# A change to a kernel

A Trainium2 kernel in Tile. Each change is traced through the code before it is run; then its result is given, and at the end why.

## The inputs

From the reference program:

~~~python
D_MODEL = 1024
BATCH = 1
SEQ = 1024
DEPTH = 1
MEM_LEN = 256
SSM_WIDTH = D_MODEL // 2
SSM_GROUP = 16
SSM_GROUPS = SSM_WIDTH // SSM_GROUP
SSM_STATE = 64
SSM_LOG_STEP_MIN = math.log(1e-3)
SSM_LOG_STEP_MAX = math.log(1e-1)
GLA_WIDTH = D_MODEL - SSM_WIDTH
GLA_HEADS = 4
GLA_DV = GLA_WIDTH // GLA_HEADS
GLA_DK = GLA_DV // 2
GLA_KEY_WIDTH = GLA_HEADS * GLA_DK
GLA_GATE_RANK = 16
GLA_TAU = 16.0
GLA_CHUNK = 16
MIX_WIDTH = SSM_WIDTH + GLA_WIDTH
IN_COLS = SSM_WIDTH + 2 * GLA_KEY_WIDTH + 2 * GLA_WIDTH + GLA_GATE_RANK
MEM_HEADS = 4
MEM_HEAD_DIM = D_MODEL // MEM_HEADS
D_FF = 4 * D_MODEL
DN_ALPHA = (2.0 * DEPTH) ** 0.25
DN_BETA = (8.0 * DEPTH) ** -0.25
LN_EPS = 1e-5
kernel_name = "hybrid_s5_gla_memxattn_deepnorm"
~~~

The reference program's inputs, by name, type and shape:

~~~text
x: float32 [1, 1024, 1024]
mem: float32 [1, 256, 1024]
emb_ln_g: float32 [1024]
emb_ln_b: float32 [1024]
mem_ln_g: float32 [1024]
mem_ln_b: float32 [1024]
w_in: float32 [1, 1024, 2064]
ssm_lam_re: float32 [1, 32, 64]
ssm_lam_im: float32 [1, 32, 64]
ssm_log_step: float32 [1, 32]
ssm_b_re: float32 [1, 32, 64, 16]
ssm_b_im: float32 [1, 32, 64, 16]
ssm_c_re: float32 [1, 32, 16, 64]
ssm_c_im: float32 [1, 32, 16, 64]
ssm_d: float32 [1, 32, 16]
w_glu: float32 [1, 512, 512]
b_glu: float32 [1, 512]
w_gate_up: float32 [1, 16, 256]
b_gate: float32 [1, 256]
gla_norm_g: float32 [1, 512]
w_out: float32 [1, 1024, 1024]
ln1_g: float32 [1, 1024]
ln1_b: float32 [1, 1024]
w_mq: float32 [1, 1024, 1024]
w_mkv: float32 [1, 1024, 2048]
w_mo: float32 [1, 1024, 1024]
ln2_g: float32 [1, 1024]
ln2_b: float32 [1, 1024]
w_ff1: float32 [1, 1024, 4096]
w_ff2: float32 [1, 4096, 1024]
ln3_g: float32 [1, 1024]
ln3_b: float32 [1, 1024]
~~~

## The kernel

This version passes the check below. Parts that the changes do not touch are left out, as marked.

~~~python
from contextlib import ExitStack, contextmanager
import concourse.bass as bass
import concourse.tile as tile
from concourse import mybir
from concourse._compat import with_exitstack
F32 = mybir.dt.float32
F32R = mybir.dt.float32r
I32 = mybir.dt.int32
U8 = mybir.dt.uint8
AF = mybir.ActivationFunctionType
ALU = mybir.AluOpType
AX = mybir.AxisListType
PSUM = bass.MemoryType.PSUM
DRAM = bass.MemoryType.DRAM
P = 128
D = 1024
SEQ = 1024
NT = SEQ // P
MEM = 256
NG = 32
NJ = NG // 2
SH = 16
T = 8
EPS = 1e-5
ALPHA = 2.0 ** 0.25
TAU = 16.0
LEVELS = (1, 2, 4, 8, 16, 32, 64)
MAGIC = 12582912.0
FP = 30
FA = 2.6
FB = 4
FT = 4
LIGHT = 191
MT = 64
ML = 15
GE = 2.6
GA = 8.0
MW = 3
MV0 = 3
MO0 = 2
MWR = 4
MWU = 7
MQK = 3
MVV = 11
MW1 = 3
MV1 = 3
MO1 = 3
MQ0 = 255
ON = 206
MWA = 15
LAGO = 3
MWS = 11
MW0 = 13
MD = 255
MU1 = 89
LEADU = 4
EDGE = 8
RE = 160
OE = 16
PP = 0
# ... lines 61 to 68 left out
TE = 1
CM = 255
GLN = 53
KE = 32
GD = (0,)
GB = 5.0
GC = 15
# ... lines 76 to 84 left out
):
    nc = tc.nc
    V = nc.vector
    A = nc.scalar
    G = nc.gpsimd
    PE = nc.tensor
# ... lines 91 to 93 left out
    NGRP = 16
    dram = ctx.enter_context(tc.tile_pool(name="dram", bufs=1, space=DRAM))
    h0_d = dram.tile([SEQ, D], F32, name="h0_d")
    u_d = dram.tile([512, T, P], F32, name="u_d")
    y_d = dram.tile([512, T, P], F32, name="y_d")
    gk_d = dram.tile([P, 2, SEQ], F32, name="gk_d")
    v_d = dram.tile([SEQ, 512], F32, name="v_d")
    sr_d = dram.tile([SEQ, 512], F32, name="sr_d")
    a_d = dram.tile([D, D], F32, name="a_d")
    vw_d = dram.tile([D, D], F32, name="vw_d")
    g_d = dram.tile([7, NGRP, P, 512], F32, name="g_d")
    p1_d = dram.tile([EDGE, P, 512], F32, name="p1_d")
    taps_d = dram.tile([NJ // 2, SH, 2, 2, 2 * P], F32, name="taps_d")
    const = ctx.enter_context(tc.tile_pool(name="const", bufs=1))
    small = ctx.enter_context(tc.tile_pool(name="small", bufs=4))
    rowp = ctx.enter_context(tc.tile_pool(name="rowp", bufs=1))
    rawp = ctx.enter_context(tc.tile_pool(name="rawp", bufs=4))
    wp = ctx.enter_context(tc.tile_pool(name="wp", bufs=5))
    arena = ctx.enter_context(tc.tile_pool(name="arena", bufs=9))
    stage = ctx.enter_context(tc.tile_pool(name="stage", bufs=2))
    psp = ctx.enter_context(tc.tile_pool(name="psp", bufs=2, space=PSUM))
    def slot(name, shape, dtype=F32):
        return arena.tile(shape, dtype, tag="s", name=name)
    def bank(tag="d", shape=(P, 512)):
        return psp.tile(list(shape), F32, tag=tag, bufs={"d": 3, "s": 3, "g": 2}[tag], name="ps_" + tag)
    def traced(e):
        return next(i for i in reversed(nc.cur_bb.bb.instructions) if i.engine == e.engine)
    @contextmanager
    def behind(*ins):
        with ExitStack() as z:
            for i in ins or (traced(V),):
                z.enter_context(tc.issue_after(i))
            yield
    def ts(e, o, i, s1, s2=None, op0=ALU.mult, op1=None):
        if s2 is None:
            e.tensor_scalar(out=o, in0=i, scalar1=s1, scalar2=None, op0=op0)
        else:
            e.tensor_scalar(out=o, in0=i, scalar1=s1, scalar2=s2, op0=op0, op1=op1)
    def tt(e, o, a, b, op):
        e.tensor_tensor(out=o, in0=a, in1=b, op=op)
    def stt(e, o, a, s, b, op0, op1):
        e.scalar_tensor_tensor(out=o, in0=a, scalar=s, in1=b, op0=op0, op1=op1)
    def act(o, i, f=AF.Copy, **kw):
        A.activation(out=o, in_=i, func=f, **kw)
    def split(hi, lo, src, scale=None, e=nc.vector):
        if scale is None:
            act(hi, src)
            tt(e, lo, src, hi.bitcast(F32), ALU.subtract)
        else:
            act(hi, src, scale=scale)
            stt(V, lo, src, scale, hi.bitcast(F32), ALU.mult, ALU.subtract)
    P3 = ((0, 0), (0, 1), (1, 0))
    def mm3(o, lhs, rhs, first, last, more=False):
        for n, (i, j) in enumerate(P3):
            PE.matmul(o, lhs(i), rhs(j), start=first and n == 0, stop=last and n == 2, skip_group_check=more)
    def rsqrt1(y, v, eps, t):
        vh, w = t[:, 0:1], t[:, 1:2]
        ts(V, vh, v, eps, -0.5, ALU.add, ALU.mult)
        ts(V, y.bitcast(I32), vh.bitcast(I32), -0.5, 1597463007.0 - 2.0 ** 30 - 2.0 ** 22, ALU.mult, ALU.add)
        for _ in range(3):
            stt(V, w, y, vh, y, ALU.mult, ALU.mult)
            stt(V, y, w, 1.5, y, ALU.add, ALU.mult)
    def rsqrt_n(y, v, eps, t):
        n = y.shape[1]
        vh, w = t[:, 0:n], t[:, n:2 * n]
        ts(V, vh, v, eps, -0.5, ALU.add, ALU.mult)
        ts(V, y.bitcast(I32), vh.bitcast(I32), -0.5, 1597463007.0 - 2.0 ** 30 - 2.0 ** 22, ALU.mult, ALU.add)
        for _ in range(3):
            tt(V, w, y, y, ALU.mult)
            tt(V, w, w, vh, ALU.mult)
            stt(V, y, w, 1.5, y, ALU.add, ALU.mult)
    ident = const.tile([P, P], F32, name="ident")
    G.memset(ident, 0.0)
    G.affine_select(out=ident, in_=ident, compare_op=ALU.not_equal, fill=1.0, base=0,
                    pattern=[[-1, P]], channel_multiplier=1)
    def eng(bits, i):
        return V if bits >> i & 1 else G
    def weight(src, shape, e=nc.vector, hl=None):
        raw = rawp.tile(shape, F32, tag="raw", name="raw")
        nc.sync.dma_start(out=raw, in_=src)
        if hl is None:
            hl = wp.tile([P, 2] + list(shape[1:]), F32R, tag="w", name="hl")
        split(hl[:, 0], hl[:, 1], raw, e=e)
        return hl
    def wcols(src, k0, c0, e=nc.vector, hl=None):
        return weight(src[k0 * P:(k0 + 2) * P, c0:c0 + 512].rearrange("(k p) n -> p k n", p=P), [P, 2, 512], e, hl)
    def ln_rows(g, b):
        r = rowp.tile([P, 2, D], F32, tag="row", name="row")
        for i, v in enumerate((g, b)):
            if len(v.shape) == 1:
                v = v.rearrange("(o n) -> o n", o=1)
            nc.sync.dma_start(out=r[:, i, :], in_=v.to_broadcast([P, D]))
        return r
    def norm_stats(xt, st=None):
        mv = small.tile([P, 2], F32, tag="mv", name="mv")
        tq = small.tile([P, 4], F32, tag="tq", name="tq")
        half_done = st is not None
        if not half_done:
            st = small.tile([P, 2, 6], F32, tag="st", name="st")
        for i in range(1 if half_done else 0, 2):
            V.bn_stats(out=st[:, i, :], in_=xt[:, i * 512:(i + 1) * 512])
        V.bn_aggr(out=mv, in_=st)
        rsqrt1(tq[:, 0:1], mv[:, 1:2], EPS, tq[:, 1:3])
        return mv, tq
    def layer_norm(xt, rows, light=False, st=None, alone=False):
        mv, tq = norm_stats(xt, st)
        lo_, hi_ = slice(0, 512), slice(512, D)
        if alone:
            stt(V, xt, xt, mv[:, 0:1], rows[:, 0, :], ALU.subtract, ALU.mult)
            stt(V, xt, xt, tq[:, 0:1], rows[:, 1, :], ALU.mult, ALU.add)
            return
        if light:
            stt(V, xt[:, lo_], xt[:, lo_], mv[:, 0:1], rows[:, 0, lo_], ALU.subtract, ALU.mult)
            stt(V, tq[:, 3:4], mv[:, 0:1], -1.0, tq[:, 0:1], ALU.mult, ALU.mult)
            act(xt[:, hi_], xt[:, hi_], AF.Identity, scale=tq[:, 0:1], bias=tq[:, 3:4])
            tt(G, xt[:, hi_], xt[:, hi_], rows[:, 0, hi_], ALU.mult)
        else:
            stt(V, xt, xt, mv[:, 0:1], rows[:, 0, :], ALU.subtract, ALU.mult)
            act(xt[:, hi_], xt[:, hi_], scale=tq[:, 0:1])
        stt(V, xt[:, lo_], xt[:, lo_], tq[:, 0:1], rows[:, 1, lo_], ALU.mult, ALU.add)
        tt(G, xt[:, hi_], xt[:, hi_], rows[:, 1, hi_], ALU.add)
    def transposes(src_ap, dst):
        for b in range(2):
            pt = bank("s", (P, 4, P))
            for j in range(4):
                PE.transpose(pt[:, j, :], src_ap(4 * b + j), ident)
            hi, lo = dst(b)
            split(hi, lo, pt)
    act(small.tile([P, 1], F32, tag="sm2", name="a0"), ident[:, 0:1], AF.Tanh)
    mrow = slot("mrow", [P, 4, D])
    mnT = slot("mnT", [P, 2, 8, MEM], F32R)
    prm_s = slot("prm", [P, 4096])
    gbr = mrow[0:16, 0, 0:P]
    gb = mrow[:, 0, P:P + 16]
    for mt in range(2):
        nc.sync.dma_start(out=mrow[:, 2 + mt, :], in_=mem[mt * P:(mt + 1) * P, :])
    for i, v in enumerate((mem_ln_g, mem_ln_b)):
        nc.scalar.dma_start(out=gbr[8 * i:8 * i + 8, :], in_=v.rearrange("(k p) -> k p", p=P))
    gps = bank("g")
# ... lines 233 to 237 left out
        mv, tq = norm_stats(xm)
# ... lines 239 to 254 left out
    lst = const.tile([P, 2], F32, name="lst")
# ... lines 256 to 259 left out
    G.tensor_copy(out=pm[64:80, :].rearrange("j (g p) -> j g p", g=2),
                  in_=lst[64:80, :].unsqueeze(2).to_broadcast([16, 2, 64]))
# ... lines 262 to 266 left out
    def h0(k, hl):
        return h0T[k // 4][hl][:, k % 4, :]
    class Filler:
        def __init__(self, *streams):
            self.streams = list(streams)
        def __iter__(self):
            for z in self.streams:
                yield from z
        def run(self, us=1e9):
            while us > 0 and self.streams:
                c = next(self.streams[0], None)
                if c is None:
                    self.streams.pop(0)
                else:
                    us -= c
    def alternate(*streams):
        streams = [(iter(z), n) for z, n in streams]
        while streams:
            for z in list(streams):
                for _ in range(z[1]):
                    c = next(z[0], None)
                    if c is None:
                        streams.remove(z)
                        break
                    yield c
    def mem_w(c0):
        bits = {0: MW, D: MV0}.get(c0, MV1 if c0 >= D else MW1)
        return [weight(w_mkv[kk * 512:(kk + 1) * 512, c0:c0 + 256].rearrange("(k p) n -> p k n", p=P), [P, 4, 256],
                       eng(bits, kk))
                for kk in range(2)]
    def mem_proj(ws):
        ps = bank("d", (P, 2, MEM))
        for dk in range(2):
            for k in range(8):
                mm3(ps[:, dk, :], lambda i: ws[k // 4][:, i, k % 4, dk * P:(dk + 1) * P],
                    lambda j: mnT[:, j, k, :], k == 0, k == 7)
            yield 2.6
        o = stage.tile([P, 2, 2, MEM], F32R, tag="kv", bufs=1, name="kvT")
        split(o[:, 0], o[:, 1], ps)
        return o
    def mem_load(h):
        ws = mem_w(h * 256)
        raws = []
        for ch in range(2):
            raw = rawp.tile([P, 4, 256], F32, tag="raw", name="wq")
            nc.sync.dma_start(out=raw, in_=w_mq[ch * 512:(ch + 1) * 512, h * 256:(h + 1) * 256]
                              .rearrange("(k p) n -> p k n", p=P))
            raws.append(raw)
        return ws, raws
    def mem_wqT(raw, tag):
        wq = wp.tile([P, 2, 2, 512], F32R, tag="w", name="wqT")
        for dk in range(2):
            ps = bank(tag, (P, 4, P))
            for ck in range(4):
                PE.transpose(ps[:, ck, :], raw[:, ck, dk * P:(dk + 1) * P], ident)
            split(wq[:, 0, dk, :], wq[:, 1, dk, :], ps.rearrange("p a c -> p (a c)"))
        return wq
    def mem_stream(heads, tag, room=None):
        nxt = mem_load(heads[0])
        yield 0
        for h in heads:
# ... lines 328 to 334 left out
            for r0 in range(0, D, 256):
# ... lines 336 to 341 left out
                st = stage.tile([P, 2, MEM], F32, tag="rt", bufs=3, name="ast")
# ... lines 343 to 352 left out
            for n in range(2):
                for mt in range(2):
# ... lines 355 to 359 left out
                    st = (prm_s[:, z:z + 512] if room is not None and z
                          else stage.tile([P, 512], F32, tag="rt", bufs=3, name="vst"))
# ... lines 362 to 365 left out
    def z_block(w, tok, t, epi):
        po = bank()
        for k in range(8):
            mm3(po, lambda i: tok(h0(k, i), t), lambda j: w[k // 2][:, j, k % 2, :], k == 0, k == 7)
        epi(t, po)
    def z_tm(w, tok, epi):
        for t in range(NT):
            z_block(w, tok, t, epi)
    def tok_block(ap, t):
        return ap[:, t * P:(t + 1) * P]
    def tok_stride(ap, t):
        return ap.rearrange("p (c t) -> p t c", t=T)[:, t, :]
    def load_x(tk):
        nc.sync.dma_start(out=xs[tk // 4][:, tk % 4, :], in_=x[tk * P:(tk + 1) * P, :])
# ... lines 380 to 382 left out
    for tk in range(4):
        load_x(tk)
    fill.run(F2)
    rows = ln_rows(emb_ln_g, emb_ln_b)
    fill.run(F3)
    h0T = [[slot(f"h0T{kh}{hl}", [P, 4, SEQ], F32R) for hl in range(2)] for kh in range(2)]
    fill.run()
    wr = [wcols(w_in, 2 * kp, 1536, eng(MWR, kp)) for kp in range(4)]
    xs.append(slot("xs1", [P, 4, D]))
    ng = prm_s[:, 2944:3456]
    nc.sync.dma_start(out=ng, in_=gla_norm_g.to_broadcast([P, 512]))
    act(ng, ng, scale=0.5)
    srs = []
    def r_epi(t, po):
        th_ = stage.tile([P, 512], F32, tag="rt", bufs=3, name="rt")
        act(th_, po, AF.Tanh, scale=0.5)
        if srs:
            srs.pop()()
        stt(V, th_, th_, 1.0, po, ALU.add, ALU.mult)
        tt(eng(RE, t), th_, th_, ng, ALU.mult)
        srs.append(lambda: nc.scalar.dma_start(out=sr_d[t * P:(t + 1) * P, :], in_=th_))
    def embed(tk):
        xt = xs[tk // 4][:, tk % 4, :]
        layer_norm(xt, rows, LIGHT >> tk & 1)
        transposes(lambda k: xt[:, k * P:(k + 1) * P],
                   lambda b: tuple(h0T[b][hl][:, :, tk * P:(tk + 1) * P] for hl in range(2)))
        nc.scalar.dma_start(out=h0_d[tk * P:(tk + 1) * P, :], in_=xt)
    bglu = const.tile([P, 4], F32, name="bglu")
    bgate = const.tile([P, 2], F32, name="bgate")
    for tk in range(3):
        embed(tk)
        load_x(tk + 4)
        if tk == PP:
            pps = bank("g")
            PE.transpose(pps[:, 0:P], pm, ident)
            act(prm_s[:, 0:96], pps[:, 0:96])
            act(bglu, pps[:, 96:100], scale=0.5)
            act(bgate, pps[:, 100:102])
            cps = bank("g", (P, 2, 4, 64))
            for ri in range(2):
                for i in range(4):
                    for g in range(2):
                        PE.matmul(cps[64 * g:64 * g + 64, ri, i, :], cn[:, ri, i, :],
                                  ident.rearrange("p (j g h) -> p g j h", g=2, h=SH)[:, g], start=True, stop=True)
            act(prm_s[:, 2432:2944], cps.rearrange("p r i n -> p (r i n)"))
        if tk:
            z_block(wr, tok_block, tk - 1, r_epi)
    scr = prm_s[:, 0:1024].rearrange("p (a j) -> p a j", j=NJ)
    scr_n = [0]
    def pt(n=1):
        i = scr_n[0]
        scr_n[0] += n
        return scr[:, i, :] if n == 1 else scr[:, i:i + n, :]
    e = V
    prm = pt(6)
    lr, li, ls = prm[:, 0, :], prm[:, 2, :], prm[:, 4, :]
    cst = prm_s[:, 2432:2944]
    for tk in range(3, NT):
        embed(tk)
# ... lines 442 to 450 left out
    wg = stage.tile([P, 8, 32], F32R, tag="cn", bufs=1, name="wg")
# ... lines 452 to 464 left out
    def gate(th, a):
        po = bank("s")
        PE.matmul(po, wup[a], glr[th], start=True, stop=True)
        t1, t2 = (stage.tile([P, 512], F32, tag="rt", bufs=3, name="gst") for _ in range(2))
        act(t1, po, AF.Abs, bias=bgate[:, a:a + 1])
        act(t1, t1, AF.Exp, scale=-1.0)
        act(t1, t1, AF.Ln, bias=1.0)
        ts(V, t2, po, bgate[:, a:a + 1], 0.0, ALU.add, ALU.min)
        tt(V, t2, t2, t1, ALU.subtract)
        nc.sync.dma_start(out=gk_d[:, a, th * 512:(th + 1) * 512], in_=t2)
    gates = [(th, a) for th in range(2) for a in range(2)]
    par = rowp.tile([P, 2352], F32, tag="row", name="par")
    par_n = [0]
    def keep(*dims):
        n = 1
        for d in dims:
            n *= d
        o = par_n[0]
        par_n[0] += n
        names = "abcd"[:len(dims)]
        return par[:, o:o + n].rearrange("p (" + " ".join(names) + ") -> p " + " ".join(names),
                                         **dict(zip(names, dims)))
# ... lines 487 to 496 left out
    def exp_parts(z):
# ... lines 498 to 501 left out
        ts(e, n, n, MAGIC, op0=ALU.subtract)
# ... lines 503 to 512 left out
        return ex, ex1
    def cmul(e, o_re, o_im, a_re, a_im, b_re, b_im, t):
        tt(e, o_re, a_re, b_re, ALU.mult)
        tt(e, t, a_im, b_im, ALU.mult)
        tt(e, o_re, o_re, t, ALU.subtract)
        tt(e, o_im, a_re, b_im, ALU.mult)
        tt(e, t, a_im, b_re, ALU.mult)
        tt(e, o_im, o_im, t, ALU.add)
# ... lines 521 to 524 left out
    mag, mag1 = exp_parts(zre)
    kk, hh, x2, sn, cm1, cs = (pt() for _ in range(6))
    ts(e, kk, zim, 0.15915494309189535, MAGIC, ALU.mult, ALU.add)
    ts(e, kk, kk, MAGIC, op0=ALU.subtract)
    src = zim
    for c in (6.28125, 0.0019350051879882812, 3.0199159819e-07):
        stt(e, hh, kk, -c, src, ALU.mult, ALU.add)
        src = hh
    ts(e, hh, hh, 0.5)
    tt(e, x2, hh, hh, ALU.mult)
    f = [1.0]
    for i in range(1, 18):
        f.append(f[-1] * i)
    ts(e, sn, x2, -1.0 / f[15])
    for i, sg in ((13, 1), (11, -1), (9, 1), (7, -1), (5, 1), (3, -1)):
        stt(e, sn, sn, sg / f[i], x2, ALU.add, ALU.mult)
    stt(e, sn, sn, 1.0, hh, ALU.add, ALU.mult)
    ts(e, cs, x2, 1.0 / f[16])
    for i, sg in ((14, -1), (12, 1), (10, -1), (8, 1), (6, -1), (4, 1), (2, -1)):
        stt(e, cs, cs, sg / f[i], x2, ALU.add, ALU.mult)
    ts(e, cs, cs, 1.0, op0=ALU.add)
    stt(e, cm1, sn, -2.0, sn, ALU.mult, ALU.mult)
    stt(e, sn, sn, 2.0, cs, ALU.mult, ALU.mult)
    ts(e, cs, cm1, 1.0, op0=ALU.add)
    pw = keep(2, 9, NJ)
    tw = pt(4)
    G.memset(pw[:, 0, 0, :], 1.0)
    G.memset(pw[:, 1, 0, :], 0.0)
    tt(e, pw[:, 0, 1, :], mag, cs, ALU.mult)
    tt(e, pw[:, 1, 1, :], mag, sn, ALU.mult)
    n = 1
    while n < 8:
        bc = [pw[:, r, n, :].unsqueeze(1).to_broadcast([P, n, NJ]) for r in range(2)]
        cmul(e, pw[:, 0, n + 1:2 * n + 1, :], pw[:, 1, n + 1:2 * n + 1, :],
             pw[:, 0, 1:n + 1, :], pw[:, 1, 1:n + 1, :], bc[0], bc[1], tw[:, 0:n, :])
        n *= 2
    m8 = keep(NJ)
    tt(e, m8, mag, mag, ALU.mult)
    tt(e, m8, m8, m8, ALU.mult)
    tt(e, m8, m8, m8, ALU.mult)
    pr, pi_ = cs, sn
    for i in range(3):
        o = (pt(), pt())
        cmul(e, o[0], o[1], pr, pi_, pr, pi_, tw[:, 0, :])
        pr, pi_ = o
    E0 = keep(2, 16, NJ)
    E1 = keep(2, 8, NJ)
    te = pt(8)
    for Et, cnt in ((E0, 16), (E1, 8)):
        G.memset(Et[:, 0, 0, :], 1.0)
        G.memset(Et[:, 1, 0, :], 0.0)
        n = 1
        while n < cnt:
            bc = [z.unsqueeze(1).to_broadcast([P, n, NJ]) for z in (pr, pi_)]
            cmul(e, Et[:, 0, n:2 * n, :], Et[:, 1, n:2 * n, :], Et[:, 0, 0:n, :], Et[:, 1, 0:n, :],
                 bc[0], bc[1], te[:, 0:n, :])
            o = (pt(), pt())
            cmul(e, o[0], o[1], pr, pi_, pr, pi_, tw[:, 0, :])
            pr, pi_ = o
            n *= 2
    order = ExitStack()
    order.enter_context(behind(split_u))
    nre, den, fre, fim = (pt() for _ in range(4))
    tt(e, nre, mag1, cs, ALU.mult)
    tt(e, nre, nre, cm1, ALU.add)
    tt(e, den, lr, lr, ALU.mult)
    tt(e, fre, li, li, ALU.mult)
    tt(e, den, den, fre, ALU.add)
    V.reciprocal(den, den)
    aim = pw[:, 1, 1, :]
    tt(e, fre, nre, lr, ALU.mult)
    tt(e, hh, aim, li, ALU.mult)
    tt(e, fre, fre, hh, ALU.add)
    tt(e, fre, fre, den, ALU.mult)
    tt(e, fim, aim, lr, ALU.mult)
    tt(e, hh, nre, li, ALU.mult)
    tt(e, fim, fim, hh, ALU.subtract)
    tt(e, fim, fim, den, ALU.mult)
    Bb = keep(2, NJ, SH)
    b2 = prm_s[:, 1024:1792].rearrange("p (r j h) -> p r j h", r=3, j=NJ)
    for ri, b in enumerate((ssm_b_re, ssm_b_im)):
        nc.sync.dma_start(out=b2[:, ri], in_=b[0].rearrange("(j g) p h -> (g p) j h", g=2))
    cmul(G, Bb[:, 0], Bb[:, 1], b2[:, 0], b2[:, 1], fre.unsqueeze(2).to_broadcast([P, NJ, SH]),
         fim.unsqueeze(2).to_broadcast([P, NJ, SH]), b2[:, 2])
    mask = const.tile([P, 5, 64], U8, name="mask")
    mk = prm_s[:, 0:5 * P].rearrange("p (a t) -> p a t", a=5)
    ii, jj, xf, gt, ge = (mk[:, i, :] for i in range(5))
    ii, jj = ii.bitcast(I32), jj.bitcast(I32)
    G.iota(ii, pattern=[[1, P]], base=0, channel_multiplier=0)
    G.iota(jj, pattern=[[0, P]], base=0, channel_multiplier=1)
    tt(V, gt, ii, jj, ALU.is_gt)
    tt(V, ii, ii, jj, ALU.bitwise_xor)
    tt(V, xf, ii, gt, ALU.mult)
    def right(ap, s, two):
        return ap.rearrange("p (n w s) -> p n w s", w=2, s=s)[:, :, two, :]
    for li, s in enumerate(LEVELS[:5]):
        ts(V, ge, xf, float(s), op0=ALU.is_ge)
        stt(V, mask[:, li, :].rearrange("p (n s) -> p n s", s=s), right(xf, s, 1), float(2 * s),
            right(ge, s, 1), ALU.is_lt, ALU.mult)
    NB = 2
    class Batch:
        def __init__(self, bt):
            self.bt = bt
            sa = slot("s5", [P, 4096])
            def region(o, pat, **kw):
                n = 1
                for v in kw.values():
                    n *= v
                return sa[:, o:o + n].rearrange(pat, **kw)
            self.uT = region(0, "p (g c) -> p g c", g=2 * NB, c=P)
            self.Mt = region(512, "p (g j n) -> p g j n", j=NB, g=2, n=P)
            self.Wt = region(1024, "p (r j n) -> p r j n", r=2, j=NB, n=P)
            self.wtmp = region(1536, "p (r j n) -> p r j n", r=2, j=NB, n=P)
            self.S = region(1024, "p (r j c) -> p r j c", r=2, j=NB, c=P)
            self.rot = region(2048, "p (r j c) -> p r j c", r=2, j=NB, c=P)
            self.rs = region(2560, "p (r j c) -> p r j c", r=2, j=NB, c=P)
            self.Vt = region(3072, "p (r j t h) -> p r j t h", r=2, j=NB, t=9, h=SH)
            self.tmp = region(3648, "p (j c) -> p j c", j=NB, c=P)
            self.tmp9 = region(0, "p (r j t h) -> p r j t h", r=2, j=NB, t=9, h=SH)
    rows2 = [slice(0, 64), slice(64, 128)]
    def s5_t0(b):
        j0 = b.bt * NB
        js = slice(j0, j0 + NB)
        def outer(e, o, w, a, m, shape, signs):
            shape = [P] + shape
            for r in range(2):
                for q in range(2):
                    tt(e, (o, w)[r][:, q], a(q ^ r).to_broadcast(shape), m(r).to_broadcast(shape), ALU.mult)
            for q in range(2):
                if signs[q]:
                    tt(e, o[:, q], o[:, q], w[:, q], signs[q])
                else:
                    stt(e, o[:, q], o[:, q], -1.0, w[:, q], ALU.mult, ALU.subtract)
        outer(V, b.Vt, b.tmp9, lambda q: C2[:, q, js, :].unsqueeze(2),
              lambda r: pw[:, r, :, js].rearrange("p t j -> p j t").unsqueeze(3), [NB, 9, SH], (ALU.subtract, None))
        w_, t_ = (z.rearrange("p r j (t h) -> p r j t h", t=T) for z in (b.wtmp, b.rs))
        outer(V, w_, t_, lambda q: Bb[:, q, js, :].unsqueeze(2),
              lambda r: pw[:, r, 0:8, js].rearrange("p t j -> p j t")[:, :, ::-1].unsqueeze(3), [NB, T, SH],
              (ALU.subtract, ALU.add))
        w_, t_ = (z.rearrange("p r j (a b) -> p r j a b", a=8) for z in (b.rot, b.S))
        outer(eng(CM, b.bt), w_, t_, lambda q: E0[:, q, :, js].rearrange("p a j -> p j a").unsqueeze(2),
              lambda r: E1[:, r, :, js].rearrange("p a j -> p j a").unsqueeze(3), [NB, 8, 16], (ALU.subtract, ALU.add))
    def s5_t1(b):
        wps = bank("g", (P, 2 * NB, P))
        for r in range(2):
            for j in range(NB):
                PE.transpose(wps[:, r * NB + j, :], b.wtmp[:, r, j, :], ident)
        act(b.Wt.rearrange("p r j n -> p (r j n)"), wps.rearrange("p a n -> p (a n)"))
    def s5_t2(b):
        j0 = b.bt * NB
        taps = b.rs.rearrange("p r j c -> p (r j c)").rearrange("p (j n) -> p j n", j=NB)
        G.memset(taps[0:80, :, 0:P], 0.0)
        tps = [bank("g", (P, NB, P)) for _ in range(2)]
        prs = [slice(64 * gl, 64 * gl + SH) for gl in range(2)]
        for j in range(NB):
            for r in range(2):
# ... lines 681 to 683 left out
        for pr_, z in zip(prs, tps):
            act(taps[pr_, :, P + SH:2 * P], z[pr_, :, SH:P])
            tt(V, taps[pr_, :, P:P + SH], z[pr_, :, 0:SH], ED[pr_, j0:j0 + NB], ALU.add)
        td = taps_d[b.bt]
        for gl in range(2):
            nc.sync.dma_start(out=td[:, gl], in_=taps[64 * gl:64 * gl + SH])
# ... lines 690 to 692 left out
    def s5_m1(b):
        for g in range(2 * NB):
            r0 = (2 * b.bt * NB + g) * SH
            nc.sync.dma_start(out=b.uT[:, g, :], in_=u_d[r0:r0 + SH].rearrange("h t c -> t h c"))
    def s5_m2(b):
        js = slice(b.bt * NB, b.bt * NB + NB)
        rs, rot, tmp, S_, w_ = b.rs, b.rot, b.tmp, b.S, b.wtmp
# ... lines 700 to 718 left out
        tt(V, S_[:, :, :, 1:P], rs[:, :, :, 0:P - 1], ro[0], ALU.mult)
        tt(V, w_[:, :, :, 1:P], rs[:, ::-1, :, 0:P - 1], ro[1], ALU.mult)
        for r in range(2):
            tt(V, S_[:, r, :, 1:P], S_[:, r, :, 1:P], w_[:, r, :, 1:P], (ALU.subtract, ALU.add)[r])
    def s5_m3(b):
        gl1 = b.rs.rearrange("p r j c -> p (r j) c").rearrange("p (j g) c -> p j g c", g=2)
        ys = [bank("s", (P, NB, P)) for _ in range(2)]
        for j in range(NB):
            for gl in range(2):
                PE.matmul(ys[gl][:, j, :], b.Mt[:, gl, j, :], b.uT[:, 2 * j + gl, :], start=True, stop=False)
            for r in range(2):
                for gl in range(2):
                    PE.matmul(ys[gl][:, j, :], b.Vt[rows2[gl], r, j, 1:9, :].rearrange("p t h -> p (t h)"),
                              b.S[rows2[gl], r, j, :], start=False, stop=r == 1)
        for gl, yps in enumerate(ys):
            y_ = gl1[:, :, gl, :]
            act(y_, yps, AF.Square, scale=0.21145921592587034)
            stt(V, y_, y_, 1.0, yps, ALU.add, ALU.mult)
            act(y_, y_, AF.Tanh, scale=0.7978845608028654)
            stt(V, y_, y_, 1.0, yps, ALU.add, ALU.mult)
        gl1 = gl1.rearrange("p j g c -> p (j g) c")
        for g in range(2 * NB):
            r0 = (2 * b.bt * NB + g) * SH
            nc.sync.dma_start(out=y_d[r0:r0 + SH].rearrange("h t c -> t h c"), in_=gl1[:, g, :])
    NBT = NJ // NB
    bat = {}
    def s5(stage_, i):
        if i < NBT:
            if stage_ is s5_t0:
                bat[i] = Batch(i)
            stage_(bat[i])
    s5(s5_t0, 0)
    order.close()
    qk = slot("qk", [P, 4, SEQ])
    G.memset(qk[:, 0, 0:1], 0.0)
    def z_fm(w, fo, th):
        po = bank()
        for k in range(8):
            mm3(po, lambda i: w[k // 2][:, i, k % 2, fo * P:(fo + 1) * P],
                lambda j: h0(k, j)[:, th * 512:(th + 1) * 512], k == 0, k == 7)
        return po
    wgl = []
    def z_stream():
        wqk = []
        for fo in range(4):
            us = stage.tile([P, T, P], F32, tag="kv", bufs=1, name="us")
# ... lines 765 to 782 left out
        for t in range(NT):
# ... lines 784 to 788 left out
            vs = stage.tile([P, 512], F32, tag="rt", bufs=3, name="vs")
# ... lines 790 to 831 left out
    dcl = const.tile([P, 2, NT], F32, name="dcl")
    G.tensor_copy(out=dcl, in_=dc[P])
# ... lines 834 to 838 left out
        def __init__(self, name):
            self.t, self.name = {}, name
        def __call__(self, kh, th):
            if (kh, th) not in self.t:
                self.t[kh, th] = slot(f"{self.name}{kh}{th}", [P, 2, 4, 512], F32R)
            return self.t[kh, th]
        def lhs(self, k, i, t):
            return self(k // 4, t // 4)[:, i, k % 4, (t % 4) * P:(t % 4 + 1) * P]
        def rhs(self, k, j, th):
            return self(k // 4, th)[:, j, k % 4, :]
        def dst(self, t):
            return lambda b: tuple(self(b, t // 4)[:, hl, :, (t % 4) * P:(t % 4 + 1) * P] for hl in range(2))
    ya = Act("y")
    def y_split(th, k):
        hi, lo = (ya(0, th)[:, i, k, :].rearrange("p (c t) -> p c t", t=T) for i in range(2))
        with behind(traced(V), traced(A)):
            split(hi, lo, Y0[:, k, :].rearrange("p (t c) -> p c t", t=T)[:, th * 64:(th + 1) * 64, :], scale=0.25)
    R = []
    def res(t):
        return R[t // 4][:, t % 4, :]
    def load_res(th):
        R.append(slot(f"R{th}", [P, 4, D]))
        for t in range(4 * th, 4 * th + 4):
            nc.sync.dma_start(out=res(t), in_=h0_d[t * P:(t + 1) * P, :])
    ys = []
    def next_y():
        if ys:
            y_split(*ys.pop(0))
# ... lines 867 to 905 left out
    Q = g2.rearrange("p (a h t) -> p a h t", a=2, h=2)
    K = qk[:, 2:4, :]
    Am = g3.rearrange("p (c h t) -> p c h t", c=8, h=4)
    S = stage.tile([P, 2, P], F32, tag="cn", bufs=1, name="S")
# ... lines 910 to 912 left out
    hrow = [slice(0, 64), slice(64, 128)]
    def pick(ap, s, two):
        return ap.rearrange("p a (n w s) -> p a n w s", w=2, s=s)[:, :, :, two, :]
    def scores(c, s, po):
        for a in range(2):
            xr = Q[:, a, :, c * P:(c + 1) * P].rearrange("p h (n w s) -> p h n w s", w=2, s=s)[:, :, :, 1, :]
            PE.matmul(po[:, 2 * a:2 * a + 2], K[:, a, c * P:(c + 1) * P], xr, start=True, stop=True)
    prod = y1f[:, 0:2048].rearrange("p (a t) -> p a t", a=2)
    ones2 = const.tile([P, 4], F32, name="ones2")
# ... lines 922 to 926 left out
    def diagonal(hb):
# ... lines 928 to 937 left out
        dg = small.tile([P, 16], F32, tag="dg", bufs=2, name="dg")
        V.tensor_copy(dg, po.rearrange("p c a h -> p (c a h)"))
        tt((G, V)[hb], Am[:, 4 * hb:4 * hb + 4].rearrange("p c h t -> p (c h) t"),
           ident.unsqueeze(1).to_broadcast([P, 16, P]), dg.unsqueeze(2).to_broadcast([P, 16, P]), ALU.mult)
    def level(hb, li, s):
        if s == 64:
            ps = bank("g", (P, 2, 4, 64))
# ... lines 945 to 976 left out
    for li, s in enumerate(LEVELS):
# ... lines 978 to 983 left out
    def gla_load(tk):
        nc.sync.dma_start(out=v_[tk % 2], in_=v_d[tk * P:(tk + 1) * P, :])
        nc.sync.dma_start(out=sr_[tk % 2], in_=sr_d[tk * P:(tk + 1) * P, :])
    def gla_keys(tk):
        kp_ = bank("s", (P, 2, P))
        for a in range(2):
            PE.transpose(kp_[:, a, :], K[:, a, tk * P:(tk + 1) * P], ident)
        act(K[:, :, tk * P:(tk + 1) * P], kp_)
    def gla_chunk(tk):
# ... lines 993 to 1009 left out
        sq = small.tile([P, 12], F32, tag="sq", name="sq")
# ... lines 1011 to 1026 left out
    def gla_out(tk):
        yp = bank("s", (P, 4, P))
        for h in range(4):
            PE.transpose(yp[:, h, :], Am[:, tk, h, :], ident)
        split(*ya.dst(tk)(1), yp)
    late = []
    def flush(keep=0):
        while len(late) > keep:
            late.pop(0)()
    def block(a, w, ks, n, t, epi, lag):
        po = bank()
        for k in ks:
            mm3(po, lambda i: a.lhs(k, i, t), lambda j: w[(k - ks[0]) // 2][:, j, k % 2, :], k == ks[0], k == ks[-1])
        flush(lag - 1)
        epi(n, t, po)
    def dense(a, wsrc, epi, lag, room=(), ahead=None):
        for n in range(2):
            w = [wcols(wsrc, 2 * kp, n * 512, eng(MD, 4 * n + kp), room[kp] if n == 0 and kp < len(room) else None)
                 for kp in range(4)]
            if n and ahead:
                ahead()
            for t in range(NT):
                block(a, w, range(8), n, t, epi, lag)
    def post_norm(put, rows, scale=ALPHA, ahead=False):
        half = stage.tile([P, NT, 2, 6], F32, tag="cn", bufs=1, name="half") if ahead else None
# ... lines 1052 to 1071 left out
    for tk in range(NT + 2):
# ... lines 1073 to 1088 left out
    def softmax_epi(n, t, po):
        sm = small.tile([P, 3, 2], F32, tag="sm", name="sm")
        V.reduce_max(out=sm[:, 0, :], in_=po.rearrange("p (h m) -> p h m", h=2), axis=AX.X)
        ts(V, sm[:, 0, :], sm[:, 0, :], -1.0 / 16.0)
        pr_ = stage.tile([P, 2, MEM], F32, tag="rt", bufs=3, name="prob")
# ... lines 1094 to 1098 left out
        def tail():
            pt_ = bank("s", (P, 4, P))
            for b in range(4):
                PE.transpose(pt_[:, b, :], pr_[:, b // 2, (b % 2) * P:(b % 2 + 1) * P], ident)
            hi, lo = pa.dst(t)(n)
            split(hi, lo, pt_)
# ... lines 1105 to 1108 left out
    def xpart(n):
        if n not in xp:
            xp[n] = slot("x" + n, [P, 2, 4, 512], F32R)
        return xp[n]
    def x_cut(n, m, src, e=nc.vector):
        split(xpart(n)[:, 0, :, m * P:(m + 1) * P], xpart(n)[:, 1, :, m * P:(m + 1) * P], src, e=e)
    def x_tile(t):
# ... lines 1116 to 1118 left out
        def turn(src):
            pt = bank("s", (P, 4, P))
            for j in range(4):
                PE.transpose(pt[:, j, :], src[:, j * P:(j + 1) * P], ident)
            return pt
# ... lines 1124 to 1127 left out
        d1, d3, d2 = (stage.tile([P, 512], F32, tag="rt", bufs=3, name="xd") for _ in range(3))
# ... lines 1129 to 1141 left out
    UP = (("a11", "b11", "g", True), ("a12", "b21", "g", False), ("s1", "t1", "s", True), ("s3", "t3", "d", False),
# ... lines 1143 to 1149 left out
    def w1_load(j):
        if j in w1r or j >= len(segs):
            return
        (g, ks), w1r[j] = segs[j], {}
        if len(ks) == 5:
            nc.sync.dma_start(out=pr1[:, g % 4], in_=p1_d[g])
        for f_ in range(1 if len(ks) == 2 else 2):
            raw = rawp.tile([P, 8, P], F32, tag="raw", name="raw")
            nc.sync.dma_start(out=raw, in_=w_ff1[:, (2 * g + f_) * P:(2 * g + f_ + 1) * P].rearrange("(k p) n -> p k n", p=P))
            for kh in range(2):
                w1r[j]["a%d%d" % (f_ + 1, kh + 1)] = raw[:, 4 * kh:4 * kh + 4, :].rearrange("p k n -> p (k n)")
# ... lines 1161 to 1175 left out
    def up_first():
        z = wp.tile([P, 2, 2, 512], F32R, tag="w", name="w1q")
        upq.extend(z[:, i] for i in range(2))
        w1_load(0)
        w1_load(1)
        for u in ups[:2]:
            w1_prep(*u)
    dense(pa, vw_d, post_norm(lambda t: x_tile(t) if t < 4 else None, ln_rows(ln2_g, ln2_b), ahead=True), LAG3, ahead=up_first)
    flush()
    for _ in range(2):
        z = wp.tile([P, 2, 2, 512], F32R, tag="w", name="w1q")
        upq += [z[:, i] for i in range(2)]
    wr_, hb_ = (wp.tile([P, 4, 512], F32, tag="w", name=n) for n in ("w1s", "hid"))
    hk_ = stage.tile([P, 2, 512], F32, tag="kv", bufs=1, name="hid")
    pr1 = rowp.tile([P, 4, 512], F32, tag="row", name="pr")
# ... lines 1191 to 1193 left out
    def hid_block():
        nblk[0] += 1
        return blocks[(nblk[0] - 1) % len(blocks)]
    DOWN = ("a11", "a12", "s4", "s1", "s2", "s3", "a22")
    hid = {}
    def hid_store(g, n):
        nc.sync.dma_start(out=g_d[DOWN.index(n), g], in_=hid[g][n])
    def relu2(o, i):
        act(o, i, AF.Relu)
        act(o, o, AF.Square)
# ... lines 1204 to 1255 left out
    NP = NGRP // 2
    NS = 7 * NP
# ... lines 1258 to 1261 left out
    def half(n, gp):
        return res_b[n][gp // 4][:, 2 * (gp % 4):2 * (gp % 4) + 2, :]
    def resident(n, gp):
        if gp % 4 == 0:
            res_b[n].append(slot(n, [P, 8, 512]))
        f_, c = {"t": (0, 0), "b12": (0, 1), "b22": (1, 1)}[n]
        nc.sync.dma_start(out=half(n, gp), in_=w2[f_][:, 2 * gp:2 * gp + 2, c * 512:(c + 1) * 512])
    def down_load(s):
        k, gp = divmod(s, NP)
        ar[s] = rawp.tile([P, 2, 512], F32, tag="raw", name="ha")
# ... lines 1272 to 1276 left out
        if k in (1, 4):
            b21[s] = rawp.tile([P, 2, 512], F32, tag="raw", name="b21")
# ... lines 1279 to 1281 left out
    def halves(hi, lo, src, e=nc.vector):
        act(hi, src)
        tt(e, lo, src, hi.bitcast(F32), ALU.subtract)
# ... lines 1285 to 1292 left out
        t_, b12, b22 = (lambda n=n: half(n, gp) for n in ("t", "b12", "b22"))
# ... lines 1294 to 1308 left out
    def quarter(q, m):
        return res(4 * q[0] + m)[:, q[1] * 512:(q[1] + 1) * 512]
# ... lines 1311 to 1332 left out
    def stats(t, n, nw=512):
        if t not in sts:
            sts[t] = small.tile([P, D // nw, 6], F32, tag="st" if nw == 512 else "st4", name="st")
        for i in range(512 // nw):
            j = n * 512 // nw + i
            V.bn_stats(out=sts[t][:, j, :], in_=res(t)[:, j * nw:(j + 1) * nw])
    def last_stats(ts_):
        n = len(ts_)
        mv = small.tile([P, 16], F32, tag="dg", bufs=2, name="mvn")[:, 0:8].rearrange("p (t c) -> p t c", c=2)
        tq = small.tile([P, 12], F32, tag="sq", name="tqn")
# ... lines 1343 to 1354 left out
    def last_norm(t, mean, rstd):
        for n in range(2):
            c = slice(n * 512, (n + 1) * 512)
            r, g_, b_ = res(t)[:, c], rows3[:, 0, c], rows3[:, 1, c]
            stt(V, r, r, mean, g_, ALU.subtract, ALU.mult)
            if t == NT - 1:
                stt(V, r, r, rstd, b_, ALU.mult, ALU.add)
            else:
                act(r, r, scale=rstd)
                tt(G, r, r, b_, ALU.add)
            nc.sync.dma_start(out=out[t * P:(t + 1) * P, c], in_=r)
    first = []
    def half_stats(m):
        with behind():
            for n in range(2):
                stats(m, n)
            if m == 3:
                first.extend(last_stats(range(4)))
    def norm_half():
        with behind():
            last_norm(*first.pop(0))
    nl, npr = [0], [0]
    def down_ahead(load, prep):
        while nl[0] < min(load, NS):
            down_load(nl[0])
            nl[0] += 1
        while npr[0] < min(prep, NS):
            down_prep(npr[0])
            npr[0] += 1
    edge_cells = []
    def more_cells(n):
        z = slot("cell", [P, 2, 2, 2, 512], F32R)
        more = [z[:, i] for i in range(n)]
        cells.extend(more)
        return more
    def down_first():
        more_cells(2)
        edge_cells.extend(more_cells(2))
        down_ahead(2, 2)
    nw_ = 2
    for i, (j, g, k) in enumerate(ups):
# ... lines 1396 to 1399 left out
        if i == 2 * EDGE:
            blocks += [stage.tile([P, 512], F32, tag="rt", bufs=3, name="hid") for _ in range(3)]
# ... lines 1402 to 1406 left out
    for _ in range(5):
        cells.append(wp.tile([P, 2, 2, 512], F32R, tag="w", name="cell"))
    us_ = [stage.tile([P, 512], F32, tag="rt", bufs=3, name="u") for _ in range(3)]
    us_.append(stage.tile([P, 512], F32, tag="kv", bufs=1, name="u"))
    rows3 = ln_rows(ln3_g, ln3_b)
    def steps(s, banks):
        k, gp = divmod(s, NP)
        a = ac[s]
        for g in range(2):
            b = (bc_[s] if k < 6 else last_b[gp // 2][:, gp % 2])[:, :, g]
            for m, c, w, po in banks:
                mm3(po, lambda i: a[:, i, g, m * P:(m + 1) * P], lambda j: b[:, j, c:c + w],
                    gp == 0 and g == 0, gp == NP - 1 and g == 1)
# ... lines 1420 to 1435 left out
    def last_half(m):
        nw = 256 if m == 3 else 512
        stats(4 + m, 1, nw)
# ... lines 1439 to 1457 left out
_INS = ['x', 'mem', 'emb_ln_g', 'emb_ln_b', 'mem_ln_g', 'mem_ln_b', 'w_in', 'ssm_lam_re', 'ssm_lam_im',
# ... lines 1459 to 1461 left out
_OUTS = [((1, 1024, 1024), 'float32')]
def kernel(**inputs):
# ... lines 1464 to 1470 left out
    for name in _INS:
# ... lines 1472 to 1475 left out
        args.append(nc.dram_tensor(f"in_{name}_dram", a.shape, _mybir.dt.from_np(a.dtype), kind="ExternalInput").ap())
    for i, (shape, dtype) in enumerate(_OUTS):
        dt = _mybir.dt.from_np(_np.dtype(dtype))
        args.append(nc.dram_tensor(f"out_{i}_dram", shape, dt, kind="ExternalOutput").ap())
# ... lines 1480 to 1485 left out
~~~

## The check

Each version is built for the chip and then run in the instruction-level simulator with its race detector on. The run must end, and the outputs must be finite and agree with the reference within bounds. A version can fail by a data race, a semaphore race, a deadlock, NaN or inf, wrong values, a read of memory that it has not written, or a refusal by the build. The simulator fills memory that was never written with NaN and refuses most reads of bytes that still belong to an earlier tile. Tile gives a tile its slot at its first write; tiles of one tag take their slots in the order in which the code first writes them, while other ready work may be reordered; a deadlock over slots is found when the kernel is built.

## Change 1, to the kernel above

~~~diff
--- before.py
+++ after.py
@@ -30,16 +30,17 @@
 FA = 2.6
 FB = 4
 FT = 4
-LIGHT = 191
+LIGHT = 0
+AST = 248
 MT = 64
 ML = 15
 GE = 2.6
 GA = 8.0
 MW = 3
 MV0 = 3
-MO0 = 2
-MWR = 4
-MWU = 7
+MO0 = 3
+MWR = 15
+MWU = 15
 MQK = 3
 MVV = 11
 MW1 = 3
@@ -195,8 +196,20 @@
         V.bn_aggr(out=mv, in_=st)
         rsqrt1(tq[:, 0:1], mv[:, 1:2], EPS, tq[:, 1:3])
         return mv, tq
-    def layer_norm(xt, rows, light=False, st=None, alone=False):
-        mv, tq = norm_stats(xt, st)
+    def norm_stats_a(xt):
+        mv = small.tile([P, 2], F32, tag="mv", name="mv")
+        tq = small.tile([P, 4], F32, tag="tq", name="tq")
+        act(xt, xt, accum_out=tq[:, 1:2])
+        ts(V, mv[:, 0:1], tq[:, 1:2], 1.0 / D)
+        ts(V, tq[:, 3:4], tq[:, 1:2], -1.0 / D)
+        for i in range(2):
+            act(bank("g"), xt[:, i * 512:(i + 1) * 512], AF.Square, bias=tq[:, 3:4], accum_out=(tq[:, 2:3], tq[:, 0:1])[i])
+        tt(V, mv[:, 1:2], tq[:, 2:3], tq[:, 0:1], ALU.add)
+        ts(V, mv[:, 1:2], mv[:, 1:2], 1.0 / D)
+        rsqrt1(tq[:, 0:1], mv[:, 1:2], EPS, tq[:, 1:3])
+        return mv, tq
+    def layer_norm(xt, rows, light=False, st=None, alone=False, by_act=False):
+        mv, tq = norm_stats_a(xt) if by_act else norm_stats(xt, st)
         lo_, hi_ = slice(0, 512), slice(512, D)
         if alone:
             stt(V, xt, xt, mv[:, 0:1], rows[:, 0, :], ALU.subtract, ALU.mult)
@@ -403,7 +416,7 @@
         srs.append(lambda: nc.scalar.dma_start(out=sr_d[t * P:(t + 1) * P, :], in_=th_))
     def embed(tk):
         xt = xs[tk // 4][:, tk % 4, :]
-        layer_norm(xt, rows, LIGHT >> tk & 1)
+        layer_norm(xt, rows, LIGHT >> tk & 1, by_act=AST >> tk & 1)
         transposes(lambda k: xt[:, k * P:(k + 1) * P],
                    lambda b: tuple(h0T[b][hl][:, :, tk * P:(tk + 1) * P] for hl in range(2)))
         nc.scalar.dma_start(out=h0_d[tk * P:(tk + 1) * P, :], in_=xt)
@@ -558,30 +571,6 @@
         cmul(e, pw[:, 0, n + 1:2 * n + 1, :], pw[:, 1, n + 1:2 * n + 1, :],
              pw[:, 0, 1:n + 1, :], pw[:, 1, 1:n + 1, :], bc[0], bc[1], tw[:, 0:n, :])
         n *= 2
-    m8 = keep(NJ)
-    tt(e, m8, mag, mag, ALU.mult)
-    tt(e, m8, m8, m8, ALU.mult)
-    tt(e, m8, m8, m8, ALU.mult)
-    pr, pi_ = cs, sn
-    for i in range(3):
-        o = (pt(), pt())
-        cmul(e, o[0], o[1], pr, pi_, pr, pi_, tw[:, 0, :])
-        pr, pi_ = o
-    E0 = keep(2, 16, NJ)
-    E1 = keep(2, 8, NJ)
-    te = pt(8)
-    for Et, cnt in ((E0, 16), (E1, 8)):
-        G.memset(Et[:, 0, 0, :], 1.0)
-        G.memset(Et[:, 1, 0, :], 0.0)
-        n = 1
-        while n < cnt:
-            bc = [z.unsqueeze(1).to_broadcast([P, n, NJ]) for z in (pr, pi_)]
-            cmul(e, Et[:, 0, n:2 * n, :], Et[:, 1, n:2 * n, :], Et[:, 0, 0:n, :], Et[:, 1, 0:n, :],
-                 bc[0], bc[1], te[:, 0:n, :])
-            o = (pt(), pt())
-            cmul(e, o[0], o[1], pr, pi_, pr, pi_, tw[:, 0, :])
-            pr, pi_ = o
-            n *= 2
     order = ExitStack()
     order.enter_context(behind(split_u))
     nre, den, fre, fim = (pt() for _ in range(4))
@@ -606,21 +595,6 @@
         nc.sync.dma_start(out=b2[:, ri], in_=b[0].rearrange("(j g) p h -> (g p) j h", g=2))
     cmul(G, Bb[:, 0], Bb[:, 1], b2[:, 0], b2[:, 1], fre.unsqueeze(2).to_broadcast([P, NJ, SH]),
          fim.unsqueeze(2).to_broadcast([P, NJ, SH]), b2[:, 2])
-    mask = const.tile([P, 5, 64], U8, name="mask")
-    mk = prm_s[:, 0:5 * P].rearrange("p (a t) -> p a t", a=5)
-    ii, jj, xf, gt, ge = (mk[:, i, :] for i in range(5))
-    ii, jj = ii.bitcast(I32), jj.bitcast(I32)
-    G.iota(ii, pattern=[[1, P]], base=0, channel_multiplier=0)
-    G.iota(jj, pattern=[[0, P]], base=0, channel_multiplier=1)
-    tt(V, gt, ii, jj, ALU.is_gt)
-    tt(V, ii, ii, jj, ALU.bitwise_xor)
-    tt(V, xf, ii, gt, ALU.mult)
-    def right(ap, s, two):
-        return ap.rearrange("p (n w s) -> p n w s", w=2, s=s)[:, :, two, :]
-    for li, s in enumerate(LEVELS[:5]):
-        ts(V, ge, xf, float(s), op0=ALU.is_ge)
-        stt(V, mask[:, li, :].rearrange("p (n s) -> p n s", s=s), right(xf, s, 1), float(2 * s),
-            right(ge, s, 1), ALU.is_lt, ALU.mult)
     NB = 2
     class Batch:
         def __init__(self, bt):
@@ -639,29 +613,34 @@
             self.rot = region(2048, "p (r j c) -> p r j c", r=2, j=NB, c=P)
             self.rs = region(2560, "p (r j c) -> p r j c", r=2, j=NB, c=P)
             self.Vt = region(3072, "p (r j t h) -> p r j t h", r=2, j=NB, t=9, h=SH)
+            self.rt = region(512, "p (r j c) -> p r j c", r=2, j=NB, c=P)
             self.tmp = region(3648, "p (j c) -> p j c", j=NB, c=P)
             self.tmp9 = region(0, "p (r j t h) -> p r j t h", r=2, j=NB, t=9, h=SH)
     rows2 = [slice(0, 64), slice(64, 128)]
+    def outer(e, o, w, a, m, shape, signs):
+        shape = [P] + shape
+        for r in range(2):
+            for q in range(2):
+                tt(e, (o, w)[r][:, q], a(q ^ r).to_broadcast(shape), m(r).to_broadcast(shape), ALU.mult)
+        for q in range(2):
+            if signs[q]:
+                tt(e, o[:, q], o[:, q], w[:, q], signs[q])
+            else:
+                stt(e, o[:, q], o[:, q], -1.0, w[:, q], ALU.mult, ALU.subtract)
     def s5_t0(b):
         j0 = b.bt * NB
         js = slice(j0, j0 + NB)
-        def outer(e, o, w, a, m, shape, signs):
-            shape = [P] + shape
-            for r in range(2):
-                for q in range(2):
-                    tt(e, (o, w)[r][:, q], a(q ^ r).to_broadcast(shape), m(r).to_broadcast(shape), ALU.mult)
-            for q in range(2):
-                if signs[q]:
-                    tt(e, o[:, q], o[:, q], w[:, q], signs[q])
-                else:
-                    stt(e, o[:, q], o[:, q], -1.0, w[:, q], ALU.mult, ALU.subtract)
         outer(V, b.Vt, b.tmp9, lambda q: C2[:, q, js, :].unsqueeze(2),
               lambda r: pw[:, r, :, js].rearrange("p t j -> p j t").unsqueeze(3), [NB, 9, SH], (ALU.subtract, None))
         w_, t_ = (z.rearrange("p r j (t h) -> p r j t h", t=T) for z in (b.wtmp, b.rs))
         outer(V, w_, t_, lambda q: Bb[:, q, js, :].unsqueeze(2),
               lambda r: pw[:, r, 0:8, js].rearrange("p t j -> p j t")[:, :, ::-1].unsqueeze(3), [NB, T, SH],
               (ALU.subtract, ALU.add))
-        w_, t_ = (z.rearrange("p r j (a b) -> p r j a b", a=8) for z in (b.rot, b.S))
+        if b.bt:
+            s5_r0(b)
+    def s5_r0(b):
+        js = slice(b.bt * NB, b.bt * NB + NB)
+        w_, t_ = (z.rearrange("p r j (a b) -> p r j a b", a=8) for z in (b.rot, b.rt))
         outer(eng(CM, b.bt), w_, t_, lambda q: E0[:, q, :, js].rearrange("p a j -> p j a").unsqueeze(2),
               lambda r: E1[:, r, :, js].rearrange("p a j -> p j a").unsqueeze(3), [NB, 8, 16], (ALU.subtract, ALU.add))
     def s5_t1(b):
@@ -748,7 +727,47 @@
                 bat[i] = Batch(i)
             stage_(bat[i])
     s5(s5_t0, 0)
+    m8 = keep(NJ)
+    tt(e, m8, mag, mag, ALU.mult)
+    tt(e, m8, m8, m8, ALU.mult)
+    tt(e, m8, m8, m8, ALU.mult)
+    pr, pi_ = cs, sn
+    for i in range(3):
+        o = (pt(), pt())
+        cmul(e, o[0], o[1], pr, pi_, pr, pi_, tw[:, 0, :])
+        pr, pi_ = o
+    E0 = keep(2, 16, NJ)
+    E1 = keep(2, 8, NJ)
+    te = pt(8)
+    for Et, cnt in ((E0, 16), (E1, 8)):
+        G.memset(Et[:, 0, 0, :], 1.0)
+        G.memset(Et[:, 1, 0, :], 0.0)
+        n = 1
+        while n < cnt:
+            bc = [z.unsqueeze(1).to_broadcast([P, n, NJ]) for z in (pr, pi_)]
+            cmul(e, Et[:, 0, n:2 * n, :], Et[:, 1, n:2 * n, :], Et[:, 0, 0:n, :], Et[:, 1, 0:n, :],
+                 bc[0], bc[1], te[:, 0:n, :])
+            o = (pt(), pt())
+            cmul(e, o[0], o[1], pr, pi_, pr, pi_, tw[:, 0, :])
+            pr, pi_ = o
+            n *= 2
+    s5_r0(bat[0])
     order.close()
+    mask = const.tile([P, 5, 64], U8, name="mask")
+    mk = prm_s[:, 0:5 * P].rearrange("p (a t) -> p a t", a=5)
+    ii, jj, xf, gt, ge = (mk[:, i, :] for i in range(5))
+    ii, jj = ii.bitcast(I32), jj.bitcast(I32)
+    G.iota(ii, pattern=[[1, P]], base=0, channel_multiplier=0)
+    G.iota(jj, pattern=[[0, P]], base=0, channel_multiplier=1)
+    tt(V, gt, ii, jj, ALU.is_gt)
+    tt(V, ii, ii, jj, ALU.bitwise_xor)
+    tt(V, xf, ii, gt, ALU.mult)
+    def right(ap, s, two):
+        return ap.rearrange("p (n w s) -> p n w s", w=2, s=s)[:, :, two, :]
+    for li, s in enumerate(LEVELS[:5]):
+        ts(V, ge, xf, float(s), op0=ALU.is_ge)
+        stt(V, mask[:, li, :].rearrange("p (n s) -> p n s", s=s), right(xf, s, 1), float(2 * s),
+            right(ge, s, 1), ALU.is_lt, ALU.mult)
     qk = slot("qk", [P, 4, SEQ])
     G.memset(qk[:, 0, 0:1], 0.0)
     def z_fm(w, fo, th):
~~~

### Trace

1. The diff, hunk by hunk.
 - Constants: `LIGHT` becomes 0, `AST = 248` is new, `MO0` becomes 3, `MWR` and `MWU` become 15. These are engine selectors.
 - New `norm_stats_a`: tags "mv" and "tq" (pool `small`, 4 slots each) and two `bank("g")` tiles per call. `layer_norm` gains `by_act`.
 - `embed`: passes `by_act=AST >> tk & 1`.
 - The block from `m8` through the `E0`/`E1` loops moves from before `order` to after `s5(s5_t0, 0)`, still inside `order`.
 - The `mask` block moves to after `order.close()`; it writes `prm_s[:, 0:640]` and `mask`.
 - `Batch` gains `rt = region(512, ...)`. `outer` is hoisted. The third `outer` becomes `s5_r0`, with its temporary changed from `b.S` to `b.rt`.
 - `s5_r0(bat[0])` is called after the moved block.

2. Constants. `eng(bits, i)` gives V where the bit is set. `wr` uses `eng(MWR, kp)` for kp 0..3: 4 = 0b100 put only kp 2 on V, and 15 puts all four there. The operation is `tt(e, lo, src, hi.bitcast(F32), ALU.subtract)` with raw and hl tiles in SBUF, legal on V. The uses of `MO0` and `MWU` are on left-out lines; moving a subtract from G to V removes no access that V lacks. `LIGHT = 0` selects the `else` branch for every tk: `stt` on the whole row, then `act(xt[:, hi_], ..., scale=tq[:, 0:1])`, then the two adds of `rows[:, 1]`. Both halves become (x − mean)·g·rstd + b, so the formula is the same.

3. `AST = 248` is 0b11111000, so tk 0, 1 and 2 use `norm_stats` and tk 3 to 7 use `norm_stats_a`. For tk = 3, xt is `xs[0][:, 3, :]`, filled by `load_x(3)` before the embeds. For tk 4 to 6 the loader ran in the first loop as `load_x(tk + 4)`, covering rows 4, 5 and 6. Row 7's load is not in the printed lines of the second loop; the previous kernel's `embed(7)` needed it at the same place, and the diff leaves those lines alone.

4. The columns of `norm_stats_a`, by hand.
 - `act(xt, xt, accum_out=tq[:, 1:2])` rewrites xt with itself and puts the row sum in column 1.
 - `mv[:, 0:1]` = sum/1024; `tq[:, 3:4]` = −sum/1024.
 - i = 0: Square of (x + tq3) on columns 0..511, sum to tq2. i = 1: columns 512..1023, sum to tq0.
 - `mv[:, 1:2]` = (tq2 + tq0)/1024, the variance about the mean.
 - `rsqrt1(tq[:, 0:1], mv[:, 1:2], EPS, tq[:, 1:3])` overwrites columns 1, 2 and 0.
 Question: does any overwritten column still have a reader? Column 1 was read by both `ts` lines, columns 2 and 0 by the `tt`, all traced earlier; column 3's last reader is the second Square. In the non-light branch only `mv[:, 0:1]` and `tq[:, 0:1]` are read afterwards. Every column is written before it is read. The crossings ACT to V and V to ACT are on declared operands, which Tile turns into semaphores.

5. Operand legality there. The Trainium skill's ScalarE page gives an ACTIVATE a scale and bias as immediates or `[128,1]` pointers, an accumulator output, and function Square. The discarded output is fp32 in PSUM, a 4-byte write, 512 values = one 2 KiB bank. Squares in fp32 with a mean already subtracted lose no accuracy that matters, and the skill's tables page gives Square a budget of 1 ULP.

6. Bank "g" slots. The question is whether a never-read tile can hold its slot or collide. Each call takes two of the two "g" banks, and each tile's only accessor is one ACT write, after which it releases. The earlier printed users are `pps` and `cps` at tk = 0, both evacuated by the `act` lines in that branch. Later users (`s5_t1`, `s5_t2`, `level`) first write after these in code order. No printed "g" tile is held open across an embed. Total banks remain 3 + 3 + 2 = 8.

7. The moved `m8`/`E0`/`E1` block: inputs. It reads `mag`, `cs`, `sn` and `tw`. Between the old and new place the code writes `nre`, `den`, `fre`, `fim`, `hh`, `Bb`, `b2` and batch 0's tile. `hh` is a separate `pt()` slot, not an input of the block. `pt` never reuses an index, so new indices are disjoint: the block takes 6 + 8 + 14 = 28 slots in either place, and the total is unchanged. `b2` starts at column 1024, past the 64 × 16 = 1024 columns of `scr`. `cs`, `sn` and `mag` therefore survive.

8. `keep` offsets. `Bb` (512) is now taken before `m8` (16), `E0` (512) and `E1` (256). The same set is taken, so the end offset in `par`'s 2352 columns is the same; only positions change, and every use is by name.

9. Rebound names. `e` is still V at the new place, since `outer`'s `e` is a parameter. `n` is reset to 1 inside each loop. `li` is rebound by the mask loop, after its readers `fre` and `hh`, as previously. `outer` at kernel level closes over `tt` and `stt` only.

10. Mask over `scr`. `mk` is `prm_s[:, 0:640]`, which covers scratch slots 0 to 39, including `mag`, `cs`, `sn`. Suspicion: does `mask` now clobber a live input of `E0`? The mask lines come after the whole moved block and after `s5_r0(bat[0])`, so in trace order the iota writes follow the last `scr` reads, and G waits on V by the WAR dependency. Had `mask` stayed in place, it would have clobbered them; it moved with them. `mask` itself is read in later code (`level` is partly left out), after its new write.

11. `rt` overlap. `rt` is columns 512..1023, the same as `Mt`; `tmp9` is 0 + 2·2·9·16 = 576 columns, so 512..575 overlap. In `s5_t0` the `tmp9` reads come before `s5_r0` writes `rt`, both within one tile, tracked, and both on V (`CM` = 255). `Mt` is filled from the taps in the later stage; its loading lines are left out but belong to a stage run after t0. For batches 1 to 7, `if b.bt: s5_r0(b)` runs within t0; for batch 0 the explicit call precedes every later stage. `rot` is 2048..2559, untouched between. `S` is no longer written here, and the printed `s5_m2` lines write its columns 1:P; its remaining lines are left out. `Wt`, in the same columns, is fully written by `s5_t1`.

12. `order`. `behind(split_u)` adds edges from one earlier instruction to later ones on its engine; the moved V work joins them. `split_u` was traced earlier, so none of its inputs can depend on `E0`. G's memsets have no printed dependence that loops back. No cycle appears.

13. Weighing. The riskiest new access is the mask's overlay on `scr`, closed by its move after `s5_r0(bat[0])`; next is `rt` on `Mt`, closed by stage order. No fault was found on printed lines. The forecast is that the version should pass, with residual doubt on left-out lines.

Verdict before the run: it passes the check (chance of passing: 87 in 100).

### Result

The version passed the check. It also gave the right result on a Trainium2 chip.

## Why change 1 passed

A near version produced NaN or inf:

~~~text
NonfiniteError: par_1114 has 1392 nonfinite elements, 33.984375%
~~~

From that version to this one:

~~~diff
--- before.py
+++ after.py
@@ -596,19 +596,4 @@
     cmul(G, Bb[:, 0], Bb[:, 1], b2[:, 0], b2[:, 1], fre.unsqueeze(2).to_broadcast([P, NJ, SH]),
          fim.unsqueeze(2).to_broadcast([P, NJ, SH]), b2[:, 2])
-    mask = const.tile([P, 5, 64], U8, name="mask")
-    mk = prm_s[:, 0:5 * P].rearrange("p (a t) -> p a t", a=5)
-    ii, jj, xf, gt, ge = (mk[:, i, :] for i in range(5))
-    ii, jj = ii.bitcast(I32), jj.bitcast(I32)
-    G.iota(ii, pattern=[[1, P]], base=0, channel_multiplier=0)
-    G.iota(jj, pattern=[[0, P]], base=0, channel_multiplier=1)
-    tt(V, gt, ii, jj, ALU.is_gt)
-    tt(V, ii, ii, jj, ALU.bitwise_xor)
-    tt(V, xf, ii, gt, ALU.mult)
-    def right(ap, s, two):
-        return ap.rearrange("p (n w s) -> p n w s", w=2, s=s)[:, :, two, :]
-    for li, s in enumerate(LEVELS[:5]):
-        ts(V, ge, xf, float(s), op0=ALU.is_ge)
-        stt(V, mask[:, li, :].rearrange("p (n s) -> p n s", s=s), right(xf, s, 1), float(2 * s),
-            right(ge, s, 1), ALU.is_lt, ALU.mult)
     NB = 2
     class Batch:
@@ -769,4 +754,19 @@
     s5_r0(bat[0])
     order.close()
+    mask = const.tile([P, 5, 64], U8, name="mask")
+    mk = prm_s[:, 0:5 * P].rearrange("p (a t) -> p a t", a=5)
+    ii, jj, xf, gt, ge = (mk[:, i, :] for i in range(5))
+    ii, jj = ii.bitcast(I32), jj.bitcast(I32)
+    G.iota(ii, pattern=[[1, P]], base=0, channel_multiplier=0)
+    G.iota(jj, pattern=[[0, P]], base=0, channel_multiplier=1)
+    tt(V, gt, ii, jj, ALU.is_gt)
+    tt(V, ii, ii, jj, ALU.bitwise_xor)
+    tt(V, xf, ii, gt, ALU.mult)
+    def right(ap, s, two):
+        return ap.rearrange("p (n w s) -> p n w s", w=2, s=s)[:, :, two, :]
+    for li, s in enumerate(LEVELS[:5]):
+        ts(V, ge, xf, float(s), op0=ALU.is_ge)
+        stt(V, mask[:, li, :].rearrange("p (n s) -> p n s", s=s), right(xf, s, 1), float(2 * s),
+            right(ge, s, 1), ALU.is_lt, ALU.mult)
     qk = slot("qk", [P, 4, SEQ])
     G.memset(qk[:, 0, 0:1], 0.0)
~~~

The weak place is scratch reuse. `scr = prm_s[:, 0:1024]` holds `cs` and `sn`, and `mag` too if the left-out lines of `exp_parts` take it from `pt`, and `mk = prm_s[:, 0:5 * P]` overlays columns 0 to 639, which is scratch slots 0 to 39 of 16 columns each. The change delays the last readers of those slots: `tt(e, m8, mag, mag, ALU.mult)` and `pr, pi_ = cs, sn` now follow `s5(s5_t0, 0)`. What keeps them right is that the mask block moves as well, to after `s5_r0(bat[0])` and `order.close()`, so `G.iota(ii, ...)` is traced after every read of the scratch.

The near version differs only in that placement: its mask block stood before `NB = 2`, so `iota` and the mask arithmetic overwrote the slots first. Those slots then hold the integers of `ii` and `jj` or the small floats of `xf`, `gt` and `ge`, where `m8`, `E0` and `E1` expect magnitudes and a sine and cosine. The repeated squaring in `cmul` can grow such floats past fp32. The message names `par_1114`, the tile that `keep` carves `m8`, `E0` and `E1` from, with 1392 nonfinite elements. The values that overflowed first are likely products in `E0`; the message does not name the view. Tile keeps conflicting accesses in the order traced, so a value must be read before its columns are reused.

The trace in hindsight. The forecast was right. Step 10 decided it: it put `mag`, `cs` and `sn` under the 640 columns of `mk` and said that a mask left in place "would have clobbered them", which the near version's run shows. Two statements beside the deciding steps are false. Step 5 takes the 1 ULP budget of Square from the skill's tables page; it stands on the page "ScalarE: Activation LUTs". Step 6 names `pps` and `cps` as the earlier printed users of the "g" banks and misses `gps = bank("g")`, whose accesses are on left-out lines; the pass shows that it does no harm. Step 7's slot count holds: 6 for three pairs, 8 for `te`, 14 for seven doublings. The result settles the doubts on left-out lines in steps 2, 3 and 11: the users of `MO0` and `MWU`, the load of row 7, and the filling of `Mt` and `S` after `rt`.

To carry over. When a block that reads scratch views is moved later, look for a second view carved from the same tile between its old and new place, and check that the overlay's first write is still traced after the moved block's last read.
